# Normalisation transposes regrouped in PSUM by feature chunk, so each split step covers both token tiles, with reordered weight splits around the norm

A Trainium2 kernel in raw Bass, reviewed for correctness before it was run.

## The reference

~~~python
import math
import jax, jax.numpy as jnp
from jax import lax
import numpy as np
D_MODEL = 1024
BATCH = 1
SEQ = 256
DEPTH = 2
N_MIXERS = 2
HEAD_DIM = 64
N_Q_HEADS = D_MODEL // HEAD_DIM
N_KV_HEADS = N_Q_HEADS // 4
GQA_GROUP = N_Q_HEADS // N_KV_HEADS
WINDOW = 128
BLOCK = 128
REL_BUCKETS = 32
REL_MAX_DIST = 128
QKV_DIM = (N_Q_HEADS + 2 * N_KV_HEADS) * HEAD_DIM
CHUNK = 128
D_FFN_SG = 6 * D_MODEL
D_GATE = D_FFN_SG // 2
N_SG_GROUPS = 8
SG_GROUP_DIM = D_GATE // N_SG_GROUPS
N_KEYS = 128
N_EXPERTS = N_KEYS * N_KEYS
PEER_HEADS = 8
PEER_TOPK = 16
D_KEY = 256
D_HALF = D_KEY // 2
TOKEN_CHUNK = 128
NORM_EPS = 1e-6
LN_EPS = 1e-5
N_ATTN_LAYERS = (DEPTH + N_MIXERS - 1) // N_MIXERS
N_SG_LAYERS = DEPTH // N_MIXERS
kernel_name = "hybrid_swa_gmlp_peer_encoder"
def rms_norm(x, g):
    xf = x.astype(jnp.float32)
    y = xf * lax.rsqrt(jnp.mean(xf * xf, axis=-1, keepdims=True) + NORM_EPS)
    return (y * g.astype(jnp.float32)).astype(x.dtype)
def t5_bucket(rel):
    nb = REL_BUCKETS // 2
    max_exact = nb // 2
    ret = jnp.where(rel > 0, nb, 0)
    n = jnp.abs(rel)
    nf = jnp.maximum(n, 1).astype(jnp.float32)
    large = max_exact + (jnp.log(nf / max_exact) / math.log(REL_MAX_DIST / max_exact)
                         * (nb - max_exact)).astype(jnp.int32)
    large = jnp.minimum(large, nb - 1)
    return ret + jnp.where(n < max_exact, n, large)
def windowed_gqa_attention(h, w_in, w_out, sink, rel_table):
    B, S, _ = h.shape
    nb = S // BLOCK
    qkv = h @ w_in
    q, k, v = jnp.split(qkv, [N_Q_HEADS * HEAD_DIM, (N_Q_HEADS + N_KV_HEADS) * HEAD_DIM], axis=-1)
    q = q.reshape(B, nb, BLOCK, N_KV_HEADS, GQA_GROUP, HEAD_DIM) * (HEAD_DIM ** -0.5)
    k = k.reshape(B, S, N_KV_HEADS, HEAD_DIM)
    v = v.reshape(B, S, N_KV_HEADS, HEAD_DIM)
    pad = ((0, 0), (BLOCK, BLOCK), (0, 0), (0, 0))
    kp = jnp.pad(k, pad).reshape(B, nb + 2, BLOCK, N_KV_HEADS, HEAD_DIM)
    vp = jnp.pad(v, pad).reshape(B, nb + 2, BLOCK, N_KV_HEADS, HEAD_DIM)
    def band(t):
        return jnp.concatenate([t[:, :-2], t[:, 1:-1], t[:, 2:]], axis=2)
    kb, vb = band(kp), band(vp)
    qi = jnp.arange(BLOCK)[:, None]
    kj = jnp.arange(3 * BLOCK)[None, :]
    rel = kj - BLOCK - qi
    bias = rel_table[t5_bucket(rel)]
    bias = bias.astype(jnp.float32).transpose(2, 0, 1).reshape(N_KV_HEADS, GQA_GROUP, BLOCK, 3 * BLOCK)
    key_pos = (jnp.arange(nb)[:, None] - 1) * BLOCK + jnp.arange(3 * BLOCK)[None, :]
    valid = (jnp.abs(rel) <= WINDOW)[None] & ((key_pos >= 0) & (key_pos < S))[:, None, :]
    sink_f = sink.astype(jnp.float32).reshape(N_KV_HEADS, GQA_GROUP, 1, 1)
    def attend(args):
        qb, kb_, vb_, m = args
        s = jnp.einsum('bqhgd,bkhd->bhgqk', qb, kb_).astype(jnp.float32) + bias
        s = jnp.where(m, s, -jnp.inf)
        mx = jnp.maximum(jnp.max(s, axis=-1, keepdims=True), sink_f)
        p = jnp.exp(s - mx)
        denom = jnp.sum(p, axis=-1, keepdims=True) + jnp.exp(sink_f - mx)
        p = (p / denom).astype(vb_.dtype)
        return jnp.einsum('bhgqk,bkhd->bqhgd', p, vb_)
    out = lax.map(attend, (q.transpose(1, 0, 2, 3, 4, 5), kb.transpose(1, 0, 2, 3, 4),
                           vb.transpose(1, 0, 2, 3, 4), valid))
    out = out.transpose(1, 0, 2, 3, 4, 5).reshape(B, S, N_Q_HEADS * HEAD_DIM)
    return out @ w_out
def chunked_spatial_gating(h, w_in, ln_g, ln_b, w_sp, b_sp, w_out):
    B, S, _ = h.shape
    nc = S // CHUNK
    z = jax.nn.gelu(h @ w_in)
    u, v = jnp.split(z, 2, axis=-1)
    vf = v.astype(jnp.float32)
    mu = jnp.mean(vf, axis=-1, keepdims=True)
    var = jnp.mean(jnp.square(vf - mu), axis=-1, keepdims=True)
    v = ((vf - mu) * lax.rsqrt(var + LN_EPS) * ln_g.astype(jnp.float32)
         + ln_b.astype(jnp.float32)).astype(h.dtype)
    v = v.reshape(B, nc, CHUNK, N_SG_GROUPS, SG_GROUP_DIM)
    mixed = jnp.einsum('gpq,bcqgd->bcpgd', w_sp, v) + b_sp.T[None, None, :, :, None]
    gated = u * mixed.reshape(B, S, D_GATE)
    return gated @ w_out
def peer(h, w_query, sub_keys, expert_down, expert_up):
    B, S, D = h.shape
    T = B * S
    x = h.reshape(T, D)
    q = (x @ w_query).reshape(T, PEER_HEADS, 2, D_HALF)
    s = jnp.einsum('thcd,hckd->thck', q, sub_keys).astype(jnp.float32)
    s1, i1 = lax.top_k(s[:, :, 0], PEER_TOPK)
    s2, i2 = lax.top_k(s[:, :, 1], PEER_TOPK)
    cand = (s1[..., :, None] + s2[..., None, :]).reshape(T, PEER_HEADS, PEER_TOPK * PEER_TOPK)
    cidx = (i1[..., :, None] * N_KEYS + i2[..., None, :]).reshape(T, PEER_HEADS, PEER_TOPK * PEER_TOPK)
    top_s, pos = lax.top_k(cand, PEER_TOPK)
    idx = jnp.take_along_axis(cidx, pos, axis=-1)
    gate = jax.nn.softmax(top_s, axis=-1).astype(h.dtype)
    nch = T // TOKEN_CHUNK
    def experts(args):
        xc, ic, gc = args
        a = jax.nn.gelu(jnp.einsum('cd,chkd->chk', xc, expert_down[ic]))
        return jnp.einsum('chk,chkd->cd', a * gc, expert_up[ic])
    y = lax.map(experts, (x.reshape(nch, TOKEN_CHUNK, D),
                          idx.reshape(nch, TOKEN_CHUNK, PEER_HEADS, PEER_TOPK),
                          gate.reshape(nch, TOKEN_CHUNK, PEER_HEADS, PEER_TOPK)))
    return y.reshape(B, S, D)
def setup_inputs(seed: int = 0) -> dict:
    key = jax.random.key(seed)
    ks = jax.random.split(key, 20)
    nrm = jax.random.normal
    f32 = jnp.float32
    return {
        "x": nrm(ks[0], (BATCH, SEQ, D_MODEL), f32),
        "rel_table": 0.5 * nrm(ks[1], (REL_BUCKETS, N_Q_HEADS), f32),
        "mix_norm_g": 1.0 + 0.05 * nrm(ks[2], (DEPTH, D_MODEL), f32),
        "attn_w_in": nrm(ks[3], (N_ATTN_LAYERS, D_MODEL, QKV_DIM), f32) * D_MODEL ** -0.5,
        "attn_w_out": nrm(ks[4], (N_ATTN_LAYERS, N_Q_HEADS * HEAD_DIM, D_MODEL), f32) * (N_Q_HEADS * HEAD_DIM) ** -0.5,
        "attn_sink": 0.5 * nrm(ks[5], (N_ATTN_LAYERS, N_Q_HEADS), f32),
        "sg_w_in": nrm(ks[6], (N_SG_LAYERS, D_MODEL, D_FFN_SG), f32) * D_MODEL ** -0.5,
        "sg_ln_g": 1.0 + 0.05 * nrm(ks[7], (N_SG_LAYERS, D_GATE), f32),
        "sg_ln_b": 0.02 * nrm(ks[8], (N_SG_LAYERS, D_GATE), f32),
        "sg_w_spatial": nrm(ks[9], (N_SG_LAYERS, N_SG_GROUPS, CHUNK, CHUNK), f32) * CHUNK ** -0.5,
        "sg_b_spatial": 1.0 + 0.02 * nrm(ks[10], (N_SG_LAYERS, N_SG_GROUPS, CHUNK), f32),
        "sg_w_out": nrm(ks[11], (N_SG_LAYERS, D_GATE, D_MODEL), f32) * D_GATE ** -0.5,
        "ffn_norm_g": 1.0 + 0.05 * nrm(ks[12], (DEPTH, D_MODEL), f32),
        "peer_w_query": nrm(ks[13], (DEPTH, D_MODEL, PEER_HEADS * D_KEY), f32) * D_MODEL ** -0.5,
        "peer_sub_keys": nrm(ks[14], (DEPTH, PEER_HEADS, 2, N_KEYS, D_HALF), f32) * D_HALF ** -0.5,
        "peer_down": nrm(ks[15], (DEPTH, N_EXPERTS, D_MODEL), f32) * D_MODEL ** -0.5,
        "peer_up": nrm(ks[16], (DEPTH, N_EXPERTS, D_MODEL), f32) * PEER_HEADS ** -0.5,
        "final_norm_g": 1.0 + 0.05 * nrm(ks[17], (D_MODEL,), f32),
    }
def reference(x, rel_table, mix_norm_g, attn_w_in, attn_w_out, attn_sink, sg_w_in, sg_ln_g,
              sg_ln_b, sg_w_spatial, sg_b_spatial, sg_w_out, ffn_norm_g, peer_w_query,
              peer_sub_keys, peer_down, peer_up, final_norm_g):
    h = x
    for i in range(DEPTH):
        j = i // N_MIXERS
        hn = rms_norm(h, mix_norm_g[i])
        if i % N_MIXERS == 0:
            h = h + windowed_gqa_attention(hn, attn_w_in[j], attn_w_out[j], attn_sink[j], rel_table)
        else:
            h = h + chunked_spatial_gating(hn, sg_w_in[j], sg_ln_g[j], sg_ln_b[j],
                                           sg_w_spatial[j], sg_b_spatial[j], sg_w_out[j])
        h = h + peer(rms_norm(h, ffn_norm_g[i]), peer_w_query[i], peer_sub_keys[i],
                     peer_down[i], peer_up[i])
    return rms_norm(h, final_norm_g)
_drawn_inputs = setup_inputs
def setup_inputs(seed=0):
    import zlib
    import numpy as np
    out = dict(_drawn_inputs(seed))
    spreads = {}
    factors = {}
    for name, (base, spread) in spreads.items():
        noise = np.random.default_rng([zlib.crc32(name.encode()), seed]).standard_normal(out[name].shape)
        drawn = base * np.exp(spread * noise) if base else spread * noise
        out[name] = __import__('jax').numpy.asarray(drawn.astype(out[name].dtype))
    for name, factor in factors.items():
        out[name] = (out[name] * factor).astype(out[name].dtype)
    return out
~~~

## The kernel before

This version passed the check below.

Parts that the change does not touch are left out, as marked.

~~~python
from contextlib import ExitStack
import numpy as np
import concourse.bass as bass
from concourse import mybir
F32 = mybir.dt.float32
F32R = mybir.dt.float32r
BF16 = mybir.dt.bfloat16
U16 = mybir.dt.uint16
U32 = mybir.dt.uint32
ALU = mybir.AluOpType
ACT = mybir.ActivationFunctionType
AX = mybir.AxisListType
P = 128
D = 1024
T = 256
TT = T // P
KD = D // P
DEPTH = 2
HEADS, DH = 16, 64
PAIRS = HEADS // 2
KEYS = 3 * P
BUCKETS, MAX_DIST = 32, 128
FF = 3072
FT = FF // P
PH, TOPK, NK = 8, 16, 128
ITEMS = TT * PH
WIDE, NARROW = 4, 4
CAND = WIDE * TOPK + (TOPK - WIDE) * NARROW
HALF = NK // 2
SLOT = 7
SLOTS_FROM = 2
FIRST_ITEMS = 3
ZERO_UNITS = 4
TURN_ORDER = (0, 4, 1, 5, 2, 6, 3, 7)
FILL = 16
G_TILES = 4
RMS_EPS, LN_EPS = 1e-6, 1e-5
MASKED = -1.0e30
LOWEST = -3.0e38
GROUP = 4
RAW = 4
SPLIT = 4
AHEAD = 2
ATTN_UNITS, SG_V_UNITS, SG_UNITS, QUERY_UNITS = 20, 24, 72, 16
MIX_UNITS = (ATTN_UNITS, SG_UNITS)
SG_LOADS = 16
MIX_P1 = (10, FT)
def attention_units(j):
    queries = None if j > PAIRS - 3 else 6 if j == 0 else 2 * j + 5
    outputs = None if j == 0 else 2 * j + 6 if j < PAIRS - 2 else 2 * j + 5 if j == PAIRS - 2 else 2 * j + 4
    return queries, outputs
class Count:
# ... lines 53 to 65 left out
def build(nc, x, attn_units, sg_units, query_units, down_units, up_units, sub_keys, rel_table, bucket_map, sink,
          mix_g, final_g, ln_g, ln_b, w_spatial, b_spatial, out):
    h_kept = nc.dram_tensor("h_kept", (P, TT * D), F32, kind="Internal").ap()
    gates = [nc.dram_tensor(f"gates{n}", (NK, P, T), F32, kind="Internal").ap() for n in range(DEPTH)]
    bias_rows = nc.dram_tensor("bias_rows", (HEADS, 4 * P), F32, kind="Internal").ap()
    with ExitStack() as ctx:
        def sb(name, shape, dt=F32):
            return ctx.enter_context(nc.sbuf_tensor(name, shape, dt))
        def sem(name):
            return ctx.enter_context(nc.semaphore(name))
        x_hi = sb("x_hi", [P, KD, T], F32R)
        x_lo = sb("x_lo", [P, KD, T], F32R)
        raw = [sb(f"raw{s}", [P, D]) for s in range(RAW)]
        w_hi = [sb(f"w_hi{s}", [P, D], F32R) for s in range(SPLIT)]
        w_lo = [sb(f"w_lo{s}", [P, D], F32R) for s in range(SPLIT)]
        l_hi = [sb(f"l_hi{s}", [P, T], F32R) for s in range(GROUP)]
        l_lo = [sb(f"l_lo{s}", [P, T], F32R) for s in range(GROUP)]
        ident = sb("ident", [P, P])
        place = sb("place", [P, TOPK], U16)
        token = sb("token", [P, 1])
# ... lines 86 to 95 left out
        acts = big[:, :].rearrange("p (i t) -> p i t", t=T)
        def part(at, n):
            return big[:, at:at + n]
        HI = HALF * T
        H_COLUMN = HALF + 48
        KEYS_COLUMN = HALF + 22
        SCORES_COLUMN = NK - 22
# ... lines 103 to 143 left out
        pos2 = part(o + 320, 32).bitcast(U16).rearrange("p (s n e) -> p s n e", s=2, e=2)
        hit = part(o + 352, 256).bitcast(BF16).rearrange("p (s n k) -> p s n k", s=2, k=TOPK)
        chosen = part(o + 608, TOPK)
        doubled = part(o + 624, TOPK)
        vals = part(o + 640, 32).rearrange("p (m k) -> p m k", m=2)
        ids2 = part(o + 672, 16).bitcast(U16).rearrange("p (k e) -> p k e", e=2)
        ids = part(o + 688, 128).bitcast(U16).rearrange("p (t h k) -> p t h k", t=TT, h=PH)
        def earlier(head):
            n = TOPK * TOPK * head
            product = part(SCORES_COLUMN * T, n).rearrange("p (n k) -> p n k", n=TOPK)
            same = part(SCORES_COLUMN * T + n, n // 2).bitcast(BF16).rearrange("p (n k) -> p n k", n=TOPK)
            return product, same
        gain_row = part(HI + 10240, D)
        psum = ctx.enter_context(nc.psum_tensor("psum", [P, 8, 512], F32))
        y = [psum[:, 2 * t:2 * t + 2, :] for t in range(TT)]
        p1 = [psum[:, 4 + s, 0:T] for s in range(2)]
        pv = psum[:, 4, T:2 * T]
        pg = [psum[:, 6 + s, :] for s in range(2)]
        def turn_at(t, k):
            return psum[:, 4 + 2 * t + k // 4, P * (k % 4):P * (k % 4) + P]
        landed = [sem(f"landed{s}") for s in range(RAW)]
        hi_done = sem("hi_done")
        lo_done = sem("lo_done")
        used = sem("used")
        p1_read = sem("p1_read")
        l_hi_done = sem("l_hi_done")
        l_lo_done = sem("l_lo_done")
        x_landed = sem("x_landed")
        y_done = sem("y_done")
        h_done = sem("h_done")
        sq_done = sem("sq_done")
        h_stored = sem("h_stored")
        h_landed = sem("h_landed")
        const_landed = sem("const_landed")
        table_landed = sem("table_landed")
        gain_landed = sem("gain_landed")
        made = sem("made")
        ms_done = sem("ms_done")
        rstd_done = sem("rstd_done")
        scaled_done = sem("scaled_done")
        turned = sem("turned")
        xh_done = sem("xh_done")
        xl_done = sem("xl_done")
        d = sem("d")
        passed = sem("passed")
# ... lines 189 to 214 left out
        zeroed = sem("zeroed")
        added = [[sem(f"added{n}_{t}") for t in range(TT)] for n in range(DEPTH)]
        g_landed = [sem(f"g_landed{s}") for s in range(G_TILES)]
        gated_up = sem("gated_up")
# ... lines 219 to 239 left out
        def _(sp):
# ... lines 241 to 283 left out
            for q in range(2 * TT):
                t, cols = q // 2, slice(D // 2 * (q % 2), D // 2 * (q % 2) + D // 2)
                sp.wait_ge(out_done, q + 1)
                sp.dma_start(out[t * P:(t + 1) * P, cols], scaled[:, t, cols]).then_inc(out_stored, 16)
            sp.wait_ge(out_stored, 16 * 2 * TT)
        @block.gpsimd
        def _(pool):
            pool.memset(ident[:, :], 0.0).then_inc(made, 1)
            pool.wait_ge(made, 1)
            pool.memset(neg_half[:, :], -0.5).then_inc(made, 1)
# ... lines 294 to 301 left out
            pool.iota(place[:, :], [[1, TOPK]], base=0, channel_multiplier=0,
                      allow_small_or_imprecise_dtypes=True).then_inc(made, 1)
            pool.dma_start(gains[:, :, :], mix_g).then_inc(const_landed, 16)
            pool.dma_start(sink_in, sink.partition_broadcast(P)).then_inc(const_landed, 16)
            n = [0]
# ... lines 307 to 315 left out
            def load_keys(layer):
                pool.dma_start(keys_t.rearrange("p n k -> p (n k)"), sub_keys[layer]).then_inc(keys_landed, 16)
            def clear(layer, chunks, at):
                for q in chunks:
                    pool.wait_ge(used, at(q))
                    pool.dma_start(gates[layer][ZERO_UNITS * q:ZERO_UNITS * q + ZERO_UNITS].rearrange("i p t -> p i t"),
                                   zeros[:, :].rearrange("p (o t) -> p o t", o=1).broadcast_to([P, ZERO_UNITS, T])
# ... lines 323 to 345 left out
            for layer in range(DEPTH):
                if layer == 0:
                    clear(0, range(NK // ZERO_UNITS), lambda q: 7 + 13 * q // 32)
                else:
# ... lines 350 to 352 left out
                    root(slice(0, TT))
                    clear(1, range(8, 32), lambda q: at + SG_V_UNITS + 4 + q)
                roots()
                pool.wait_ge(h_done, 4 * (2 * layer + 1))
# ... lines 357 to 359 left out
                if layer == 0:
                    at = up + HALF
                    for q in range(4):
                        c = slice(q * FF // 4, (q + 1) * FF // 4)
                        for where, what in ((g_bc[:, c], ln_g[c].partition_broadcast(P)),
                                            (b_bc[:, c], ln_b[c].partition_broadcast(P)),
                                            (wsp.rearrange("p j q -> p (j q)")[:, c],
                                             w_spatial.rearrange("p j q -> p (j q)")[:, c])):
                            pool.wait_ge(used, at)
                            pool.dma_start(where, what).then_inc(sg_landed, 16)
                            at += 3
                    for q in range(4):
                        c = slice(q * FF // 4, (q + 1) * FF // 4)
                        pool.wait_ge(used, at)
                        pool.dma_start(bsp.rearrange("p j q -> p (j q)")[:, c], b_spatial[c].partition_broadcast(P)
                                       ).then_inc(sg_landed, 16)
                        at += 3
                    pool.wait_ge(used, up + KEYS_COLUMN + 16 * NK // T)
                    load_keys(1)
# ... lines 379 to 385 left out
        def _(act):
            def split_hi(n, i=0, group=GROUP):
                turns = group // RAW
                act.wait_ge(landed[n % RAW], i * (16 * turns) + 16 * (n // RAW + 1))
                if not (isinstance(i, int) and n < SPLIT):
                    act.wait_ge(used, i * group + (n - SPLIT + 1))
                act.copy(w_hi[n % SPLIT][:, :], raw[n % RAW][:, :]).then_inc(hi_done, 1)
            def squares_first(z):
                if z == 0:
                    act.wait_ge(x_landed, 16 * TT)
                else:
                    act.wait_ge(h_done, 4 * (z - 1) + 2)
                act.activation(scaled[:, 0, :], h[:, 0, :], ACT.Square, scale=D ** -0.5, accum_out=stat[:, 2, 0:1]
                               ).then_inc(sq_done, 1)
            def squares_second(z):
                if z:
                    act.wait_ge(h_done, 4 * (z - 1) + 3)
                act.activation(scaled[:, 1, 0:D // 2], h[:, 1, 0:D // 2], ACT.Square, scale=D ** -0.5,
                               accum_out=stat[:, 2, 1:2]).then_inc(sq_done, 1)
            def norm_parts(z):
                for t in range(TT):
                    for at, k in enumerate(TURN_ORDER):
                        if at < 2:
                            act.wait_ge(turned, 4 * z + 2 * t + at + 1)
                        else:
                            act.wait_ge(xl_done, TT * KD * z + KD * t + at - 1)
                        act.activation(x_hi[:, k, t * P:t * P + P], turn_at(t, k), ACT.Copy,
                                       scale=gains[:, z, k:k + 1]).then_inc(xh_done, 1)
            act.preload_act_table(ACT.Exp)
            squares_first(0)
            squares_second(0)
            for n in range(AHEAD):
                split_hi(n)
            act.wait_ge(bias_row_pe, 1)
            act.copy(bias_row_sb[0:HEADS, :], psum[0:HEADS, 0, :]).then_inc(bias_row_done, 1)
            act.wait_ge(const_landed, 32)
            for layer in range(DEPTH):
                u, p = unit0[layer], p10[layer]
                norm_parts(2 * layer)
                if layer == 0:
                    for j in range(2):
                        split_hi(j + AHEAD)
                        act.wait_ge(used, j + 1)
                        act.copy(k_t[:, j, :], p1[0]).then_inc(p1_read, 1)
                    split_hi(2 + AHEAD)
                    split_hi(3 + AHEAD)
# ... lines 432 to 446 left out
                    def take_turned(j, b, i=0):
                        act.wait_ge(pt_done, i * 4 + (2 * j + b + 1))
                        if not (j == 0 and isinstance(i, int)):
                            act.wait_ge(pv_done, i * 2 + j)
                        act.copy(prob_t[b][:, :, ::-1], psum[:, 5, :].rearrange("p (n q) -> p n q", n=4)
                                 ).then_inc(pt_read, 1)
                    take_queries(0, 4)
# ... lines 454 to 483 left out
                else:
                    with act.Fori(0, 3) as i:
                        for c in range(2):
# ... lines 487 to 489 left out
                            for t in range(TT):
                                act.activation(v_sg[:, t, bass.ds(i * 1024 + 512 * c, 512)],
                                               psum[:, 2 * c + t, :], ACT.Gelu_apprx_tanh).then_inc(zv_read, 1)
                    m = u["mix"] + SG_V_UNITS
                    def tile(j, i=0):
# ... lines 495 to 550 left out
                for n in range(searched):
                    split_hi(u["down"] + n + AHEAD)
                    evict(n)
                    item = (n - SLOTS_FROM) // SLOT + FIRST_ITEMS - 1
                    if n >= SLOTS_FROM and (n - SLOTS_FROM) % SLOT == 0:
                        exponentials(item)
                        act.preload_act_table(ACT.Gelu_apprx_tanh)
                    if n >= SLOTS_FROM and (n - SLOTS_FROM) % SLOT == 2:
                        names(item)
                def operand_hi(n, i=0):
# ... lines 561 to 576 left out
                first_operand_hi(2)
                split_hi(u["up"] + 3)
                first_operand_hi(3)
                for n in range(GROUP):
                    act.wait_ge(gated_up, NK * layer + n + 1)
                    act.copy(l_hi[n][:, P:T], acts[:, n, P:T]).then_inc(l_hi_done, 1)
                split_hi(u["up"] + 4)
                operand_hi(4)
                split_hi(u["up"] + 5)
                with act.Fori(1, NK // GROUP - 1) as i:
                    for c in range(GROUP):
                        split_hi(u["up"] + c + AHEAD, i)
                        operand_hi(c + 1, i)
                split_hi(u["up"] + NK - 2)
                operand_hi(NK - 3)
                split_hi(u["up"] + NK - 1)
                operand_hi(NK - 2)
                operand_hi(NK - 1)
                if layer < DEPTH - 1:
                    split_hi(u["up"] + NK)
                squares_first(2 * layer + 2)
                if layer < DEPTH - 1:
                    split_hi(u["up"] + NK + 1)
                squares_second(2 * layer + 2)
        @block.vector
        def _(dve):
            own = Count(d)
            def step(ins):
                own.inc(ins)
                dve.wait_ge(d, own.value())
            def split_lo(n, i=0, group=GROUP):
                dve.wait_ge(hi_done, i * group + (n + 1))
                dve.tensor_tensor(w_lo[n % SPLIT][:, :], raw[n % RAW][:, :], w_hi[n % SPLIT][:, :].bitcast(F32),
                                  ALU.subtract).then_inc(lo_done, 1)
            def halves(t):
                return [(t, slice(D // 2 * b, D // 2 * b + D // 2)) for b in range(2)]
            def norm_first(z):
                dve.wait_ge(sq_done, 2 * z + 1)
                dve.tensor_scalar(stat[:, 0, 0:1], stat[:, 2, 0:1], RMS_EPS, None, ALU.add).then_inc(ms_done, 1)
            def norm_second(z):
                step(dve.tensor_tensor_reduce(scaled[:, 1, D // 2:], h[:, 1, D // 2:], h[:, 1, D // 2:], 1.0 / D, 0.0,
                                              ALU.mult, ALU.add, stat[:, 6, 1:2]))
                dve.wait_ge(sq_done, 2 * z + 2)
                dve.scalar_tensor_tensor(out=stat[:, 0, 1:2], in0=stat[:, 2, 1:2], scalar=RMS_EPS, in1=stat[:, 6, 1:2],
                                         op0=ALU.add, op1=ALU.add).then_inc(ms_done, 1)
            def rooted(z, t):
                dve.wait_ge(rstd_done, 2 * z + (1 if z > 2 else 0) + t + 1)
            def norm(z):
                norm_first(z)
                norm_second(z)
                for t in range(TT):
                    rooted(z, t)
                    to_scaled(t)
            def to_scaled(t):
                for t, cols in halves(t):
                    dve.tensor_scalar(scaled[:, t, cols], h[:, t, cols], stat[:, 1, t:t + 1], None, ALU.mult
                                      ).then_inc(scaled_done, 1)
            def to_out(t):
                for t, cols in halves(t):
                    dve.scalar_tensor_tensor(out=scaled[:, t, cols], in0=h[:, t, cols], scalar=stat[:, 1, t:t + 1],
                                             in1=gain_row[:, cols], op0=ALU.mult, op1=ALU.mult).then_inc(out_done, 1)
            def norm_parts(z):
                for t in range(TT):
                    for at, k in enumerate(TURN_ORDER):
                        tok = slice(t * P, t * P + P)
                        dve.wait_ge(xh_done, TT * KD * z + KD * t + at + 1)
                        dve.scalar_tensor_tensor(out=x_lo[:, k, tok], in0=turn_at(t, k),
                                                 scalar=gains[:, z, k:k + 1], in1=x_hi[:, k, tok].bitcast(F32),
                                                 op0=ALU.mult, op1=ALU.subtract).then_inc(xl_done, 1)
            def residual(n, t, last_unit):
                for b, (t, cols) in enumerate(halves(t)):
                    q = 2 * t + b
                    if q < 3:
                        dve.wait_ge(y_done, 3 * n + q + 1)
                    else:
                        dve.wait_ge(used, last_unit)
                    dve.tensor_tensor(h[:, t, cols], psum[:, q, :], h[:, t, cols], ALU.add).then_inc(h_done, 1)
                dve.wait_ge(h_done, 4 * n + 2 * t + 2)
            dve.wait_ge(x_landed, 16 * TT)
            dve.wait_ge(made, 7)
            for layer in range(DEPTH):
                u, p = unit0[layer], p10[layer]
                if layer == 0:
                    norm(0)
                    for n in range(AHEAD):
                        split_lo(n)
                    dve.wait_ge(const_landed, 32)
                    step(dve.tensor_scalar(neg_sink, sink_in, -1.0, None, ALU.mult))
                norm_parts(2 * layer)
                if layer == 0:
                    for n in range(5):
                        split_lo(n + AHEAD)
                    dve.wait_ge(bias_landed, 16)
                    def scores_of(j, i=0):
                        own_pair = neg_sink[:, bass.ds(i * 4 + 2 * j, 2)]
                        dve.wait_ge(sc_done, i * 2 + (j + 1))
                        for b in range(2):
                            pr = prob[j % 2][b]
                            if not (j < 2 and isinstance(i, int)):
                                dve.wait_ge(pt_done, i * 4 + (2 * j - 3 + b))
                            step(dve.scalar_tensor_tensor(
                                out=pr, in0=psum[:, 6:8, T * b:T * b + T], scalar=DH ** -0.5,
                                in1=bias[:, bass.ds(i * 4 + 2 * j, 2), P * (1 - b):P * (1 - b) + T],
                                op0=ALU.mult, op1=ALU.add))
                            step(dve.tensor_reduce(sm[:, b, 0, :], pr, AX.X, ALU.max))
                            step(dve.scalar_tensor_tensor(out=sm[:, b, 1, :], in0=sm[:, b, 0, :], scalar=-1.0, in1=own_pair,
                                                          op0=ALU.mult, op1=ALU.min))
                            dve.tensor_tensor(sm[:, b, 3, :], sm[:, b, 1, :], own_pair, ALU.subtract).then_inc(nm_done, 1)
                    def probabilities_of(j, i=0):
                        for b in range(2):
# ... lines 687 to 689 left out
                            for hd in range(2):
                                pr = prob[j % 2][b][:, hd, :]
                                ins = dve.tensor_scalar(pr, pr, sm[:, b, 2, hd:hd + 1], None, ALU.mult)
                            ins.then_inc(p_done, 1)
                    def pair(j, i=0):
# ... lines 695 to 719 left out
                else:
# ... lines 721 to 754 left out
                    def tile(j, i=0, last=False):
# ... lines 756 to 765 left out
                        dve.wait_ge(p1_read, i * 2 + (p["mix"] + j + 1))
                        dve.tensor_tensor(gated[s], gated[s], u_t[s], ALU.mult).then_inc(gated_done, 1)
                        if not last:
                            centred = centre_v(j + 1, i)
# ... lines 770 to 1035 left out
                def operand_lo(n, i=0):
                    dve.wait_ge(l_hi_done, i * GROUP + (l0[layer]["up"] + n + 1))
                    dve.tensor_tensor(l_lo[n % GROUP][:, :].rearrange("p (o t) -> p o t", o=1), acts[:, bass.ds(i * GROUP + n, 1), :],
                                      l_hi[n % GROUP][:, :].bitcast(F32).rearrange("p (o t) -> p o t", o=1), ALU.subtract).then_inc(l_lo_done, 1)
                def first_gate(n):
                    dve.wait_ge(g_landed[n], 16 * (layer * NK // G_TILES + 1))
                    dve.tensor_tensor(acts[:, n, 0:P], acts[:, n, 0:P], g_t[n][:, 0:P], ALU.mult).then_inc(gated_first, 1)
                def first_operand_lo(n):
                    dve.wait_ge(l_hi_first, GROUP * layer + n + 1)
                    dve.tensor_tensor(l_lo[n][:, 0:P], acts[:, n, 0:P], l_hi[n][:, 0:P].bitcast(F32), ALU.subtract
                                      ).then_inc(l_lo_first, 1)
                def second_gate(n):
                    dve.wait_ge(g_second[n], 16 * (layer + 1))
                    dve.tensor_tensor(acts[:, n, P:T], acts[:, n, P:T], g_t[n][:, P:T], ALU.mult).then_inc(gated_up, 1)
                def second_operand_lo(n):
                    dve.wait_ge(l_hi_done, l0[layer]["up"] + n + 1)
                    dve.tensor_tensor(l_lo[n][:, P:T], acts[:, n, P:T], l_hi[n][:, P:T].bitcast(F32), ALU.subtract
                                      ).then_inc(l_lo_done, 1)
                dve.wait_ge(p1_read, p["down"] + GROUP)
# ... lines 1055 to 1057 left out
                first_operand_lo(1)
                split_lo(u["up"] + 2)
                first_operand_lo(2)
                split_lo(u["up"] + 3)
                first_operand_lo(3)
                dve.wait_ge(p1_read, p["down"] + NK)
# ... lines 1064 to 1067 left out
                gate(4)
                split_lo(u["up"] + 4)
                gate(5)
                operand_lo(4)
                split_lo(u["up"] + 5)
                with dve.Fori(1, NK // GROUP - 1) as i:
                    for c in range(GROUP):
                        gate(c + 2, i)
                        operand_lo(c + 1, i)
                        split_lo(u["up"] + c + AHEAD, i)
                gate(NK - 2)
                operand_lo(NK - 3)
                split_lo(u["up"] + NK - 2)
                gate(NK - 1)
                operand_lo(NK - 2)
                split_lo(u["up"] + NK - 1)
                operand_lo(NK - 1)
                dve.wait_ge(h_landed, 16 * TT * (layer + 1))
                z = 2 * layer + 2
                residual(z - 1, 0, u["up"] + NK)
                if layer < DEPTH - 1:
                    split_lo(u["up"] + NK)
                norm_first(z)
                rooted(z, 0)
                if layer < DEPTH - 1:
                    to_scaled(0)
                    split_lo(u["up"] + NK + 1)
                else:
                    dve.wait_ge(gain_landed, 16)
                    to_out(0)
                residual(z - 1, 1, u["up"] + NK)
                norm_second(z)
                rooted(z, 1)
                if layer < DEPTH - 1:
                    to_scaled(1)
                else:
                    to_out(1)
        @block.tensor
        def _(pe):
            def three(out_ap, hi_s, lo_s, hi_m, lo_m, start, stop):
                pe.matmul(out_ap, hi_s, hi_m, start=start, stop=False)
                pe.matmul(out_ap, hi_s, lo_m, start=False, stop=False)
                return pe.matmul(out_ap, lo_s, hi_m, start=False, stop=stop)
            def transposed(n, bank, read, i=0, group=GROUP, norm=None):
                s = n % SPLIT
                pe.wait_ge(lo_done, i * group + (n + 1))
                if read is not None:
                    pe.wait_ge(p1_read, read)
                for at, k in enumerate(TURN_ORDER):
                    if norm is not None:
                        pe.wait_ge(xl_done, TT * KD * norm + KD + at + 1)
                    w = slice(k * P, k * P + P)
                    ins = three(p1[bank], w_hi[s][:, w], w_lo[s][:, w], x_hi[:, k, :], x_lo[:, k, :], at == 0, at == KD - 1)
                ins.then_inc(used, 1)
            def tile_rows(n, s_l, t, first, last):
                s = n % SPLIT
                tok = slice(t * P, t * P + P)
                for b in range(2):
                    col = slice(512 * b, 512 * b + 512)
                    ins = three(psum[:, 2 * t + b, :], l_hi[s_l][:, tok], l_lo[s_l][:, tok], w_hi[s][:, col], w_lo[s][:, col],
                                first, last)
                    if last and 2 * t + b < 3:
                        ins.then_inc(y_done, 1)
                return ins
            def rows(n, s_l, operands, first, last, i=0, group=GROUP):
                pe.wait_ge(lo_done, i * group + (n + 1))
                pe.wait_ge(l_lo_done, operands)
                tile_rows(n, s_l, 0, first, last)
                tile_rows(n, s_l, 1, first, last).then_inc(used, 1)
            def fill():
                for k in range(FILL):
                    pe.transpose(psum[:, 7, P * (k % 4):P * (k % 4) + P], x_lo[:, k % KD, P:T].bitcast(F32), ident[:, :])
            def norm_turn(z):
                if z % 2:
                    fill()
                for t in range(TT):
                    for k in range(KD):
                        if k % 4 == 0:
                            pe.wait_ge(scaled_done, 4 * z + 2 * t + k // 4 + 1)
                        ins = pe.transpose(turn_at(t, k), scaled[:, t, k * P:(k + 1) * P], ident[:, :])
                        if k % 4 == 3:
                            ins.then_inc(turned, 1)
                    if z == 2 and t == 0:
                        fill()
            pe.wait_ge(made, 4)
            pe.wait_ge(table_landed, 32)
            pe.matmul(psum[0:HEADS, 0, :], table[0:BUCKETS + 1, :], bucket_sb[0:BUCKETS + 1, :], start=True, stop=True
                      ).then_inc(bias_row_pe, 1)
            for layer in range(DEPTH):
                u, p = unit0[layer], p10[layer]
                norm_turn(2 * layer)
                if layer == 0:
                    transposed(0, 0, None, norm=0)
                    transposed(1, 0, 1)
                    for n in (2, 3):
                        pe.wait_ge(lo_done, n + 1)
                        for kk in range(4):
                            k = 4 * (n - 2) + kk
                            c = slice(256 * kk, 256 * kk + 256)
                            for t in range(TT):
                                tok = slice(t * P, t * P + P)
                                ins = three(pg[t][:, 0:256], x_hi[:, k, tok], x_lo[:, k, tok], w_hi[n][:, c], w_lo[n][:, c],
                                            k == 0, k == KD - 1)
                        ins.then_inc(used, 1)
                    transposed(4, 0, 2)
                    pe.wait_ge(v_read, TT)
                    def scores_of(j, i=0):
                        pe.wait_ge(p1_read, i * 2 + (j + 3))
                        if not (j == 0 and isinstance(i, int)):
                            pe.wait_ge(nm_done, i * 4 + 2 * j)
                        for b in range(2):
                            for hd in range(2):
                                rows64 = slice(DH * hd, DH * hd + DH)
                                ins = pe.matmul(pg[hd][:, T * b:T * b + T], q_t[rows64, b * P:b * P + P],
                                                k_t[rows64, j % 2, :], start=True, stop=True)
                        ins.then_inc(sc_done, 1)
                    def turn(j, b, i=0):
                        pe.wait_ge(p_done, i * 4 + (2 * j + b + 1))
                        if not (j == 0 and b == 0 and isinstance(i, int)):
                            pe.wait_ge(pt_read, i * 4 + (2 * j + b))
                        for hd in range(2):
                            for kt in range(2):
                                n = 2 * hd + kt
                                ins = pe.transpose(psum[:, 5, n * P:n * P + P], prob[j % 2][b][:, hd, kt * P:kt * P + P],
                                                   ident[:, :])
                        ins.then_inc(pt_done, 1)
                    def pair(j, i=0):
# ... lines 1195 to 1198 left out
                        if uq:
                            if not (j == 0 and isinstance(i, int)):
                                pe.wait_ge(l_lo_done, i * 2 + j)
                            transposed(uq, 0, i * 2 + (j + 4), i)
# ... lines 1203 to 1217 left out
                    scores_of(0)
                    transposed(5, 0, 3)
                    pair(0)
                    pair(1)
                    with pe.Fori(0, 2) as i:
                        pair(2, i)
                        pair(3, i)
                    pair(6)
                    pair(7)
                    rows(19, 0, PAIRS, False, True)
                else:
                    def v_columns(i):
                        for c in range(2):
                            for n in range(4):
                                s = (u["mix"] + 4 * c + n) % SPLIT
                                pe.wait_ge(lo_done, i * 8 + (u["mix"] + 4 * c + n + 1))
                                for kk in range(2):
                                    k = 2 * n + kk
                                    pe.wait_ge(xl_done, TT * KD * 2 + KD + TURN_ORDER.index(k) + 1)
                                    col = slice(512 * kk, 512 * kk + 512)
                                    for t in range(TT):
                                        tok = slice(t * P, t * P + P)
                                        ins = three(psum[:, 2 * c + t, :], x_hi[:, k, tok], x_lo[:, k, tok],
                                                    w_hi[s][:, col], w_lo[s][:, col], k == 0, k == KD - 1)
                                ins.then_inc(used, 1)
                            if c == 0 and not isinstance(i, int):
                                pe.wait_ge(zv_read, i * 4)
                            if c == 1:
                                pe.wait_ge(zv_read, i * 4 + 2)
                    v_columns(0)
                    with pe.Fori(1, SG_V_UNITS // 8) as i:
                        v_columns(i)
                    m = u["mix"] + SG_V_UNITS
                    def mix(j, i=0):
                        pe.wait_ge(vn_done, i * 2 + (j + 1))
                        if not (j < 2 and isinstance(i, int)):
                            pe.wait_ge(gated_done, i * 2 + (j - 1))
                        for t in range(TT):
# ... lines 1256 to 1258 left out
                    def tile(j, i=0):
                        transposed(m + 2 * j - 1, j % 2, (p["mix"] + j - 1) + i * 2, i)
                        if j == 1 and isinstance(i, int):
                            mix(0)
                        mix(j, i)
# ... lines 1264 to 1274 left out
                def against_keys(c, i):
                    pe.wait_ge(p1_read, i * GROUP + (p["query"] + c + 1))
                    if not (isinstance(i, int) and layer == 0 and c < 2):
                        pe.wait_ge(s_read, i * GROUP + (QUERY_UNITS * layer + c - 1))
                    for t in range(TT):
# ... lines 1280 to 1282 left out
                def queries(i):
                    for c in range(GROUP):
                        transposed(u["query"] + c, c % 2, i * GROUP + (p["query"] + c - 1), i,
                                   norm=2 * layer + 1 if isinstance(i, int) and c == 0 else None)
                        if isinstance(i, int) and c == 1:
                            pe.wait_ge(keys_landed, 16 * (layer + 1))
                        if c:
# ... lines 1290 to 1331 left out
def kernel(x, rel_table, mix_norm_g, attn_w_in, attn_w_out, attn_sink, sg_w_in, sg_ln_g, sg_ln_b, sg_w_spatial,
# ... lines 1333 to 1378 left out
    for name, a in arrays.items():
        given["in_" + name] = np.ascontiguousarray(a)
        aps[name] = nc.dram_tensor("in_" + name, a.shape, F32, kind="ExternalInput").ap()
    out = nc.dram_tensor("out", (T, D), F32, kind="ExternalOutput").ap()
# ... lines 1383 to 1389 left out
~~~

## The change

The transposed, normalised activations for both token tiles of one feature chunk now sit side by side in PSUM. One Scalar copy and one Vector subtract therefore produce 256 columns of `x_hi` and `x_lo`, which halves the instructions and semaphore steps of each norm. `TURN_ORDER` alternates banks for the new layout so that Scalar and Vector stay on different banks, and the tensor engine starts its products chunk by chunk as `xl_done` rises. The squares for the next norm and the splits of the next weights are also reordered, to shorten the path from the last up projection to the next transposes.

~~~diff
--- before.py
+++ after.py
@@ -30,9 +30,9 @@
 SLOT = 7
 SLOTS_FROM = 2
 FIRST_ITEMS = 3
 ZERO_UNITS = 4
-TURN_ORDER = (0, 4, 1, 5, 2, 6, 3, 7)
+TURN_ORDER = (0, 2, 1, 3, 4, 6, 5, 7)
 FILL = 16
 G_TILES = 4
 RMS_EPS, LN_EPS = 1e-6, 1e-5
 MASKED = -1.0e30
@@ -158,10 +158,10 @@
         y = [psum[:, 2 * t:2 * t + 2, :] for t in range(TT)]
         p1 = [psum[:, 4 + s, 0:T] for s in range(2)]
         pv = psum[:, 4, T:2 * T]
         pg = [psum[:, 6 + s, :] for s in range(2)]
-        def turn_at(t, k):
-            return psum[:, 4 + 2 * t + k // 4, P * (k % 4):P * (k % 4) + P]
+        def turn_at(k):
+            return psum[:, 4 + k // 2, T * (k % 2):T * (k % 2) + T]
         landed = [sem(f"landed{s}") for s in range(RAW)]
         hi_done = sem("hi_done")
         lo_done = sem("lo_done")
         used = sem("used")
@@ -402,16 +402,13 @@
                     act.wait_ge(h_done, 4 * (z - 1) + 3)
                 act.activation(scaled[:, 1, 0:D // 2], h[:, 1, 0:D // 2], ACT.Square, scale=D ** -0.5,
                                accum_out=stat[:, 2, 1:2]).then_inc(sq_done, 1)
             def norm_parts(z):
-                for t in range(TT):
-                    for at, k in enumerate(TURN_ORDER):
-                        if at < 2:
-                            act.wait_ge(turned, 4 * z + 2 * t + at + 1)
-                        else:
-                            act.wait_ge(xl_done, TT * KD * z + KD * t + at - 1)
-                        act.activation(x_hi[:, k, t * P:t * P + P], turn_at(t, k), ACT.Copy,
-                                       scale=gains[:, z, k:k + 1]).then_inc(xh_done, 1)
+                for at, k in enumerate(TURN_ORDER):
+                    act.wait_ge(turned, 4 * z + k // 2 + 1)
+                    if at > 1:
+                        act.wait_ge(xl_done, KD * z + at - 1)
+                    act.activation(x_hi[:, k, :], turn_at(k), ACT.Copy, scale=gains[:, z, k:k + 1]).then_inc(xh_done, 1)
             act.preload_act_table(ACT.Exp)
             squares_first(0)
             squares_second(0)
             for n in range(AHEAD):
@@ -591,12 +588,11 @@
                 operand_hi(NK - 3)
                 split_hi(u["up"] + NK - 1)
                 operand_hi(NK - 2)
                 operand_hi(NK - 1)
+                squares_first(2 * layer + 2)
                 if layer < DEPTH - 1:
                     split_hi(u["up"] + NK)
-                squares_first(2 * layer + 2)
-                if layer < DEPTH - 1:
                     split_hi(u["up"] + NK + 1)
                 squares_second(2 * layer + 2)
         @block.vector
         def _(dve):
@@ -635,15 +631,13 @@
                 for t, cols in halves(t):
                     dve.scalar_tensor_tensor(out=scaled[:, t, cols], in0=h[:, t, cols], scalar=stat[:, 1, t:t + 1],
                                              in1=gain_row[:, cols], op0=ALU.mult, op1=ALU.mult).then_inc(out_done, 1)
             def norm_parts(z):
-                for t in range(TT):
-                    for at, k in enumerate(TURN_ORDER):
-                        tok = slice(t * P, t * P + P)
-                        dve.wait_ge(xh_done, TT * KD * z + KD * t + at + 1)
-                        dve.scalar_tensor_tensor(out=x_lo[:, k, tok], in0=turn_at(t, k),
-                                                 scalar=gains[:, z, k:k + 1], in1=x_hi[:, k, tok].bitcast(F32),
-                                                 op0=ALU.mult, op1=ALU.subtract).then_inc(xl_done, 1)
+                for at, k in enumerate(TURN_ORDER):
+                    dve.wait_ge(xh_done, KD * z + at + 1)
+                    dve.scalar_tensor_tensor(out=x_lo[:, k, :], in0=turn_at(k), scalar=gains[:, z, k:k + 1],
+                                             in1=x_hi[:, k, :].bitcast(F32), op0=ALU.mult, op1=ALU.subtract
+                                             ).then_inc(xl_done, 1)
             def residual(n, t, last_unit):
                 for b, (t, cols) in enumerate(halves(t)):
                     q = 2 * t + b
                     if q < 3:
@@ -1084,24 +1078,25 @@
                 operand_lo(NK - 1)
                 dve.wait_ge(h_landed, 16 * TT * (layer + 1))
                 z = 2 * layer + 2
                 residual(z - 1, 0, u["up"] + NK)
+                norm_first(z)
                 if layer < DEPTH - 1:
                     split_lo(u["up"] + NK)
-                norm_first(z)
-                rooted(z, 0)
-                if layer < DEPTH - 1:
+                    rooted(z, 0)
                     to_scaled(0)
-                    split_lo(u["up"] + NK + 1)
                 else:
+                    rooted(z, 0)
                     dve.wait_ge(gain_landed, 16)
                     to_out(0)
                 residual(z - 1, 1, u["up"] + NK)
                 norm_second(z)
-                rooted(z, 1)
                 if layer < DEPTH - 1:
+                    split_lo(u["up"] + NK + 1)
+                    rooted(z, 1)
                     to_scaled(1)
                 else:
+                    rooted(z, 1)
                     to_out(1)
         @block.tensor
         def _(pe):
             def three(out_ap, hi_s, lo_s, hi_m, lo_m, start, stop):
@@ -1114,9 +1109,9 @@
                 if read is not None:
                     pe.wait_ge(p1_read, read)
                 for at, k in enumerate(TURN_ORDER):
                     if norm is not None:
-                        pe.wait_ge(xl_done, TT * KD * norm + KD + at + 1)
+                        pe.wait_ge(xl_done, KD * norm + at + 1)
                     w = slice(k * P, k * P + P)
                     ins = three(p1[bank], w_hi[s][:, w], w_lo[s][:, w], x_hi[:, k, :], x_lo[:, k, :], at == 0, at == KD - 1)
                 ins.then_inc(used, 1)
             def tile_rows(n, s_l, t, first, last):
@@ -1143,10 +1138,10 @@
                 for t in range(TT):
                     for k in range(KD):
                         if k % 4 == 0:
                             pe.wait_ge(scaled_done, 4 * z + 2 * t + k // 4 + 1)
-                        ins = pe.transpose(turn_at(t, k), scaled[:, t, k * P:(k + 1) * P], ident[:, :])
-                        if k % 4 == 3:
+                        ins = pe.transpose(turn_at(k)[:, t * P:t * P + P], scaled[:, t, k * P:(k + 1) * P], ident[:, :])
+                        if t and k % 2:
                             ins.then_inc(turned, 1)
                     if z == 2 and t == 0:
                         fill()
             pe.wait_ge(made, 4)
@@ -1232,9 +1227,9 @@
                                 s = (u["mix"] + 4 * c + n) % SPLIT
                                 pe.wait_ge(lo_done, i * 8 + (u["mix"] + 4 * c + n + 1))
                                 for kk in range(2):
                                     k = 2 * n + kk
-                                    pe.wait_ge(xl_done, TT * KD * 2 + KD + TURN_ORDER.index(k) + 1)
+                                    pe.wait_ge(xl_done, KD * 2 + TURN_ORDER.index(k) + 1)
                                     col = slice(512 * kk, 512 * kk + 512)
                                     for t in range(TT):
                                         tok = slice(t * P, t * P + P)
                                         ins = three(psum[:, 2 * c + t, :], x_hi[:, k, tok], x_lo[:, k, tok],
~~~

## The check

The check is the build for the chip, then a run in the instruction-level simulator with its race detector on. The run must end, and the outputs must be finite and agree with the reference within bounds. The ways it can end:

A. it passes
B. a data race: two accesses to the same memory (SBUF, PSUM or DRAM) that nothing orders, a PSUM bank conflict among them
C. a semaphore race: a wait that different increments can meet, or an increment or clear that is not ordered with a wait and can change what the wait sees
D. deadlock or hang: instructions wait on each other for ever, whether the build finds the cycle, the simulator stops, or the run times out
E. NaN or inf turns up in an output or on the way
F. wrong values: finite, but they differ from the reference by more than the check allows
G. a read of memory that was never written or still holds another tile's data, or an access out of bounds
H. the build refuses the kernel: no space, an operand or instruction that the hardware rules do not allow, or a check of the builder such as low-precision accumulation
I. the chip stops the program with an error

## The review, before the run

**Layout.** `turn_at(k)` is now bank `4 + k // 2`, columns `T * (k % 2)` onward. Bank 4 holds k=0 and k=1, bank 5 holds 2 and 3, bank 6 holds 4 and 5, bank 7 holds 6 and 7, each for both token tiles. Before, tile 0 lived in banks 4 and 5 and tile 1 in banks 6 and 7.

**Counts.**
- `turned` rises at t=1 on odd k, four times per norm. The wait `4 * z + k // 2 + 1` matches.
- `xh_done` and `xl_done` rise 8 times per norm. All visible waits moved to `KD * z`.

**Scalar against Vector.** `TURN_ORDER` visits banks 4,5,4,5,6,7,6,7. Scalar at position `at` waits for `xl_done` of position `at - 2`, so Vector can only be on position `at - 1`, which is another bank. Safe.

**Tensor engine against the norm readers: the least trusted place.** The first product after norms 0 and 1 is `transposed(..., norm=...)` into `p1[0] = psum[:, 4, 0:T]`.
- The old wait was `TT * KD * norm + KD + at + 1`. It let the first matmul start only after all eight tile 0 reads, so banks 4 and 5 were drained. The readers still running were in banks 6 and 7.
- The new wait is `KD * norm + at + 1`. At norm 0 the first matmul needs only `xl_done >= 1`, meaning k=0 has been read.
- Position 2 is k=1, which is `psum[:, 4, 256:512]` in the same bank 4. Scalar is released for it by the same `xl_done >= 1`, and Vector reads it afterwards.
- So the tensor engine writes bank 4, columns 0:256, with nothing ordering it against Scalar's and Vector's reads of columns 256:512. Only `at == 2`, which waits for `xl_done >= 3`, is behind both reads.
- The columns are disjoint, so no value is overwritten. However, the Trainium skill's PSUM page makes any two engines on one bank and quadrant a collision, whichever columns they use.
- At norm 0 Vector runs two `split_lo` before `norm_parts`, so the tensor engine is probably already parked at this wait and the overlap is real.
- The kernel elsewhere treats banks as the unit. The `at - 1` wait serves only that purpose, and `l_lo_done` is awaited before `transposed(uq, 0, ...)`, whose `p1[0]` shares bank 4 with `pv`.
- The same conflict returns at the first query unit of each layer.

**`fill()` at norm 2.** `if z == 2 and t == 0: fill()` writes all four 128-column blocks of bank 7. In the old layout bank 7 was still empty then. Now it holds tile 0 of k=6 (columns 0:128) and k=7 (256:384), and t=1 rewrites only 128:256 and 384:512. Features 768 to 1023 of tokens 0 to 127 become transposed `x_lo` residue, close to zero. The spatial-gating layer would be badly wrong with finite values. This is a second certain fault, but it comes a whole layer later. The fill at odd z precedes all turns and is harmless.

**Other buffers.**
- `x_lo` read by `fill` against its rewrite: the later `turned` increment follows on the same engine. Safe.
- Bank 6 is now written at t=0. Its earlier visible users, scores and keys among them, finished long before `scaled_done`. Safe.
- `v_columns` writes banks 0 to 3 and waits per chunk through `TURN_ORDER.index(k)`. Safe.
- `transposed(1, 0, 1)` and later units follow all eight `xl_done` waits. Safe.

**Reordered splits.** `squares_first` needs `h_done` from `residual(z - 1, 0)`, which needs `y_done` and, before it, `h_landed`. `split_lo(u["up"] + NK)` follows `norm_first`, and its Scalar partner follows `squares_first`. `squares_second` comes after both splits, whose slots the tensor engine has already released. No cycle.

**Numerics and shapes.** The [128, 256] operands agree on both sides and the split arithmetic is unchanged.

The bank 4 conflict occurs first, at norm 0.

Chances: A 3%, B 70%, C 1%, D 2%, E 1%, F 20%, G 1%, H 1%, I 1%.
Forecast: B.

## The result

The version failed with a data race.

~~~text
PsumBankConflict: PSUM bank conflict (core 0): PE WRITE(psum) and the earlier Activation READ(psum) both use PSUM bank 4, partitions 0-31, and nothing orders them: the earlier instruction is Activation instruction #8 and engine PE is only synchronized with Activation instructions through #6. Two engines may not access one 2048-byte PSUM bank within the same 32-partition quadrant at the same time, reads included and whether or not their bytes overlap (here partitions 0-127 on Activation and 0-127 on PE): the bank is one single-ported RAM per partition and the hardware does not arbitrate. On trn2 the NEFF runs to completion and NRT reports TRAINIUM_NC_ERROR_TYPE_PSUM_COLLISION (NRT_EXEC_COMPLETED_WITH_ERR, code 1004), a colliding read can return corrupted data and a colliding Activation or DVE write is mostly dropped; measured for every pairing of a PE write, an Activation read or write and a DVE read or write in one block, clean across quadrants and across banks. Order the two with a semaphore wait, or put them on different banks. (neuron-cc's scheduler fences such pairs, in a pass concourse does not run; Tile serializes the accesses to each PSUM bank.)
Prior Instruction I-2420 : ACT Activation wait:S[xl_done]>=1 out=[dt.float32r@x_hi_set+256:[[2048, 128], [1, 256]]] in=[dt.float32@psum_set+2304:[[4096, 128], [1, 256]], 0, dt.float32@gains_set+1:[[32, 128], [1, 1]], 0] func=ActivationFunctionType.Copy  update:S[xh_done]++1
Current Instruction I-8712 :  PE Matmult wait:S[xl_done]>=1 out=[dt.float32@psum_set+2048:[[4096, 128], [1, 256]]] in=[dt.float32r@x_hi_set:[[2048, 128], [1, 256]], dt.float32r@w_hi0_set:[[1024, 128], [1, 128]]] start_tensor_calc=True stop_tensor_calc=False tile_size=(128, 128) tile_position=(0, 0) 
~~~

## The repair

A later version passed the same check. Against the failing version:

~~~diff
--- before.py
+++ after.py
@@ -153,20 +153,21 @@
             product = part(SCORES_COLUMN * T, n).rearrange("p (n k) -> p n k", n=TOPK)
             same = part(SCORES_COLUMN * T + n, n // 2).bitcast(BF16).rearrange("p (n k) -> p n k", n=TOPK)
             return product, same
         gain_row = part(HI + 10240, D)
         psum = ctx.enter_context(nc.psum_tensor("psum", [P, 8, 512], F32))
         y = [psum[:, 2 * t:2 * t + 2, :] for t in range(TT)]
         p1 = [psum[:, 4 + s, 0:T] for s in range(2)]
         pv = psum[:, 4, T:2 * T]
         pg = [psum[:, 6 + s, :] for s in range(2)]
-        def turn_at(k):
-            return psum[:, 4 + k // 2, T * (k % 2):T * (k % 2) + T]
+        def turn_at(z, k):
+            bank = ((4, 5, 6, 7) if z == 2 else (6, 7, 0, 1))[k // 2]
+            return psum[:, bank, T * (k % 2):T * (k % 2) + T]
         landed = [sem(f"landed{s}") for s in range(RAW)]
         hi_done = sem("hi_done")
         lo_done = sem("lo_done")
         used = sem("used")
         p1_read = sem("p1_read")
         l_hi_done = sem("l_hi_done")
         l_lo_done = sem("l_lo_done")
         x_landed = sem("x_landed")
         y_done = sem("y_done")
@@ -401,26 +402,26 @@
                 if z:
                     act.wait_ge(h_done, 4 * (z - 1) + 3)
                 act.activation(scaled[:, 1, 0:D // 2], h[:, 1, 0:D // 2], ACT.Square, scale=D ** -0.5,
                                accum_out=stat[:, 2, 1:2]).then_inc(sq_done, 1)
             def norm_parts(z):
                 for at, k in enumerate(TURN_ORDER):
                     act.wait_ge(turned, 4 * z + k // 2 + 1)
                     if at > 1:
                         act.wait_ge(xl_done, KD * z + at - 1)
-                    act.activation(x_hi[:, k, :], turn_at(k), ACT.Copy, scale=gains[:, z, k:k + 1]).then_inc(xh_done, 1)
+                    act.activation(x_hi[:, k, :], turn_at(z, k), ACT.Copy, scale=gains[:, z, k:k + 1]).then_inc(xh_done, 1)
             act.preload_act_table(ACT.Exp)
             squares_first(0)
             squares_second(0)
             for n in range(AHEAD):
                 split_hi(n)
             act.wait_ge(bias_row_pe, 1)
-            act.copy(bias_row_sb[0:HEADS, :], psum[0:HEADS, 0, :]).then_inc(bias_row_done, 1)
+            act.copy(bias_row_sb[0:HEADS, :], psum[0:HEADS, 4, :]).then_inc(bias_row_done, 1)
             act.wait_ge(const_landed, 32)
             for layer in range(DEPTH):
                 u, p = unit0[layer], p10[layer]
                 norm_parts(2 * layer)
                 if layer == 0:
                     for j in range(2):
                         split_hi(j + AHEAD)
                         act.wait_ge(used, j + 1)
                         act.copy(k_t[:, j, :], p1[0]).then_inc(p1_read, 1)
@@ -628,19 +629,19 @@
                     dve.tensor_scalar(scaled[:, t, cols], h[:, t, cols], stat[:, 1, t:t + 1], None, ALU.mult
                                       ).then_inc(scaled_done, 1)
             def to_out(t):
                 for t, cols in halves(t):
                     dve.scalar_tensor_tensor(out=scaled[:, t, cols], in0=h[:, t, cols], scalar=stat[:, 1, t:t + 1],
                                              in1=gain_row[:, cols], op0=ALU.mult, op1=ALU.mult).then_inc(out_done, 1)
             def norm_parts(z):
                 for at, k in enumerate(TURN_ORDER):
                     dve.wait_ge(xh_done, KD * z + at + 1)
-                    dve.scalar_tensor_tensor(out=x_lo[:, k, :], in0=turn_at(k), scalar=gains[:, z, k:k + 1],
+                    dve.scalar_tensor_tensor(out=x_lo[:, k, :], in0=turn_at(z, k), scalar=gains[:, z, k:k + 1],
                                              in1=x_hi[:, k, :].bitcast(F32), op0=ALU.mult, op1=ALU.subtract
                                              ).then_inc(xl_done, 1)
             def residual(n, t, last_unit):
                 for b, (t, cols) in enumerate(halves(t)):
                     q = 2 * t + b
                     if q < 3:
                         dve.wait_ge(y_done, 3 * n + q + 1)
                     else:
                         dve.wait_ge(used, last_unit)
@@ -1123,36 +1124,36 @@
                                 first, last)
                     if last and 2 * t + b < 3:
                         ins.then_inc(y_done, 1)
                 return ins
             def rows(n, s_l, operands, first, last, i=0, group=GROUP):
                 pe.wait_ge(lo_done, i * group + (n + 1))
                 pe.wait_ge(l_lo_done, operands)
                 tile_rows(n, s_l, 0, first, last)
                 tile_rows(n, s_l, 1, first, last).then_inc(used, 1)
-            def fill():
+            def fill(bank):
                 for k in range(FILL):
-                    pe.transpose(psum[:, 7, P * (k % 4):P * (k % 4) + P], x_lo[:, k % KD, P:T].bitcast(F32), ident[:, :])
+                    pe.transpose(psum[:, bank, P * (k % 4):P * (k % 4) + P], x_lo[:, k % KD, P:T].bitcast(F32), ident[:, :])
             def norm_turn(z):
                 if z % 2:
-                    fill()
+                    fill(7)
                 for t in range(TT):
                     for k in range(KD):
                         if k % 4 == 0:
                             pe.wait_ge(scaled_done, 4 * z + 2 * t + k // 4 + 1)
-                        ins = pe.transpose(turn_at(k)[:, t * P:t * P + P], scaled[:, t, k * P:(k + 1) * P], ident[:, :])
+                        ins = pe.transpose(turn_at(z, k)[:, t * P:t * P + P], scaled[:, t, k * P:(k + 1) * P], ident[:, :])
                         if t and k % 2:
                             ins.then_inc(turned, 1)
                     if z == 2 and t == 0:
-                        fill()
+                        fill(0)
             pe.wait_ge(made, 4)
             pe.wait_ge(table_landed, 32)
-            pe.matmul(psum[0:HEADS, 0, :], table[0:BUCKETS + 1, :], bucket_sb[0:BUCKETS + 1, :], start=True, stop=True
+            pe.matmul(psum[0:HEADS, 4, :], table[0:BUCKETS + 1, :], bucket_sb[0:BUCKETS + 1, :], start=True, stop=True
                       ).then_inc(bias_row_pe, 1)
             for layer in range(DEPTH):
                 u, p = unit0[layer], p10[layer]
                 norm_turn(2 * layer)
                 if layer == 0:
                     transposed(0, 0, None, norm=0)
                     transposed(1, 0, 1)
                     for n in (2, 3):
                         pe.wait_ge(lo_done, n + 1)
~~~

## Which parts matter

Each of these was run through the same check:

- only the part of the repair at lines 417 to 417 (from `act.copy(bias_row_sb[0:HEADS, :], psum[0:HEADS, 0, :]).then_inc(bias_r`) of the failing version: read memory that it had not written, or went out of bounds ("RuntimeError: Attempt to read data for psum tensor psum (id: 1) accessed memory that's partially uninitialized")
- the repair without its part at lines 417 to 417 (from `act.copy(bias_row_sb[0:HEADS, :], psum[0:HEADS, 0, :]).then_inc(bias_r`) of the failing version: read memory that it had not written, or went out of bounds ("RuntimeError: Attempt to read data for psum tensor psum (id: 1) accessed memory that's partially uninitialized")

## Why

The new layout puts feature chunks k=0 and k=1 into one bank. `turn_at(k)` returns bank `4 + k // 2`, so k=0 is bank 4, columns 0 to 255, and k=1 is bank 4, columns 256 to 511. The first product after norm 0, `transposed(0, 0, None, norm=0)`, writes `p1[0]`, which is `psum[:, 4, 0:T]` in that same bank.

The message fits this by its operands. A PSUM row is 4096 fp32 and a bank is 512.
- The PE output `psum_set+2048` is bank 4, column 0, with `x_hi` chunk 0 and `w_hi0`. This is position 0 of `transposed`, waiting `KD * 0 + 0 + 1`, so `xl_done>=1`.
- The Activation input `psum_set+2304` is bank 4, column 256, with `gains_set+1` and `x_hi_set+256`. This is k=1 in norm 0, at position 2 of `TURN_ORDER`, and its wait `KD * z + at - 1` is also `xl_done>=1`.

Order of events: the Vector engine finishes chunk 0 and raises `xl_done` to 1. That one increment releases both the Scalar read of k=1 and the PE write into the same bank. PE has followed the Scalar engine only as far as chunk 0. Position 2 of `transposed`, which waits for `xl_done >= 3`, is the first that lies behind both reads of k=1.

The old wait was `TT * KD * norm + KD + at + 1`, or 9 for the first matmul at norm 0. All eight tile 0 chunks had then been read out of banks 4 and 5, and the remaining readers were in banks 6 and 7. Layout and wait changed together, and the separation was lost.

**The repair.** `turn_at(z, k)` puts the turns of every norm but z=2 into banks 6, 7, 0 and 1, so `p1` in banks 4 and 5 no longer meets them. This removes the conflict itself and does not merely quiet the checker. In the printed lines for z=2, `residual(…, 0)` reads banks 0 and 1 before `to_scaled(0)`. The matching lines for norms 1 and 3 are left out, so that these banks are free there for the same reason is an inference, with which the later version's pass agrees. At z=2 the turns stay in 4 to 7 because `v_columns` writes banks 0 to 3.

The bias-row lines follow from the move. With k=4 and k=5 now in bank 0, nothing visible orders the Scalar copy out of `psum[0:HEADS, 0, :]` before PE's transposes (inference, not run). In bank 4 that copy precedes `norm_parts` on the Scalar engine, and `xl_done` orders PE's later write behind it.

`fill(0)` removes a second fault. In the failing version, at z=2, `fill()` overwrites all of bank 7 after tile 0 of k=6 and k=7 has been placed there, and t=1 rewrites only half of it. The failing run stopped before this point, so its effect is not run. `fill(7)` and the call sites of `turn_at` only carry the new arguments.

**What the part runs decide.** Changing only the copy's bank, or everything but it, makes the copy read a bank the bias matmul did not write. Both fail on partially uninitialized PSUM. They show that the matmul and the copy must move together. They do not test the turn banks or the fill separately.

The later version keeps `TURN_ORDER` and the reordered squares and splits, so these need no undoing. Holding position 0 of `transposed` until `xl_done >= 3`, with the failing version's banks, might also clear this report. It would leave the fill fault, and it is not run.

## On a chip

Yes, it can do harm on a chip whenever the two accesses overlap, and the same semaphore increment releases both. The Trainium skill's PSUM page says that such a pair on one bank and quadrant raises `PSUM_COLLISION`, status 1004, even at disjoint columns, and that colliding reads mostly get wrong data, which here would be `x_hi` for k=1. Whether the two overlap in every run is not shown.

## The review in hindsight

The review named the fault and its place correctly, and chose the letter that came out. The deciding step was setting the wait of the first matmul, `xl_done >= 1`, against the Scalar wait for k=1, the same `xl_done >= 1`, and mapping both to bank 4. It also reconstructed what the old wait had protected, and it did not let disjoint columns close the suspicion.

Its second finding, `fill()` overwriting tile 0 of k=6 and k=7 in bank 7 at norm 2, follows from the code. The later version sends that fill to bank 0, which fits, but no run isolates it. The claim that the conflict returns at the query units is likewise not run.

## What to carry to other kernels

When a PSUM layout is regrouped, list for each bank which engine still reads it at the moment another engine's next write is released, and count that wait in the new numbering. Disjoint columns in one bank and quadrant do not separate two engines. When a buffer moves to another bank, check every other user of both the old and the new bank, filler writes included, and move a writer and its reader together.
